# A change to a kernel

A Trainium2 kernel in Tile. Each change is traced through the code before it is run; then its result is given, and at the end why.

## The inputs

From the reference program:

~~~python
D_MODEL = 1024
BATCH = 1
SEQ = 2048
DEPTH = 1
D_MIX = 2 * D_MODEL
D_ATT = D_MIX // 2
D_MLSTM = D_MIX - D_ATT
ATT_HEADS = 8
ATT_HEAD_DIM = D_ATT // ATT_HEADS
DILATED_PATTERNS = ((128, 1), (512, 4), (2048, 16))
MLSTM_HEADS = 4
MLSTM_HEAD_DIM = D_MLSTM // MLSTM_HEADS
QKV_BLOCK = 4
CONV_WIDTH = 4
MLSTM_CHUNK = 64
NORM_EPS = 1e-6
D_IN = 4 * D_ATT + 3 * D_MLSTM
kernel_name = "hybrid_dilated_attn_mlstm_block"
_drawn_inputs = setup_inputs
def setup_inputs(seed: int = 0) -> dict:
    key = jax.random.key(seed)
    ks = jax.random.split(key, 14)
    f32 = jnp.float32
    nrm = lambda k, shape, scale: jax.random.normal(k, shape, f32) * scale
    nblk = D_MLSTM // QKV_BLOCK
    return {
        "x": nrm(ks[0], (BATCH, SEQ, D_MODEL), 1.0),
        "norm_g": 1.0 + nrm(ks[1], (DEPTH, D_MODEL), 0.02),
        "w_in": nrm(ks[2], (DEPTH, D_MODEL, D_IN), D_MODEL ** -0.5),
        "conv_w": nrm(ks[3], (DEPTH, CONV_WIDTH, D_MLSTM), CONV_WIDTH ** -0.5),
        "conv_b": nrm(ks[4], (DEPTH, D_MLSTM), 0.02),
        "w_qm": nrm(ks[5], (DEPTH, nblk, QKV_BLOCK, QKV_BLOCK), QKV_BLOCK ** -0.5),
        "w_km": nrm(ks[6], (DEPTH, nblk, QKV_BLOCK, QKV_BLOCK), QKV_BLOCK ** -0.5),
        "w_vm": nrm(ks[7], (DEPTH, nblk, QKV_BLOCK, QKV_BLOCK), QKV_BLOCK ** -0.5),
        "w_if": nrm(ks[8], (DEPTH, 3 * D_MLSTM, 2 * MLSTM_HEADS), (3 * D_MLSTM) ** -0.5),
        "b_i": nrm(ks[9], (DEPTH, MLSTM_HEADS), 0.1),
        "b_f": jnp.linspace(3.0, 6.0, MLSTM_HEADS, dtype=f32)[None] + nrm(ks[10], (DEPTH, MLSTM_HEADS), 0.1),
        "hn_g": 1.0 + nrm(ks[11], (DEPTH, D_MLSTM), 0.02),
        "w_out": nrm(ks[12], (DEPTH, D_MIX, D_MODEL), D_MIX ** -0.5),
        "final_g": 1.0 + nrm(ks[13], (D_MODEL,), 0.02),
    }
def setup_inputs(seed=0):
    import zlib
    import numpy as np
    out = dict(_drawn_inputs(seed))
    spreads = {}
    factors = {'norm_g': 2.957, 'conv_b': 4.993, 'b_i': 200.0, 'hn_g': 67.446, 'final_g': 20.414}
    for name, (base, spread) in spreads.items():
        noise = np.random.default_rng([zlib.crc32(name.encode()), seed]).standard_normal(out[name].shape)
        drawn = base * np.exp(spread * noise) if base else spread * noise
        out[name] = __import__('jax').numpy.asarray(drawn.astype(out[name].dtype))
    for name, factor in factors.items():
        out[name] = (out[name] * factor).astype(out[name].dtype)
    return out
~~~

## The kernel

This version passes the check below. Parts that the changes do not touch are left out, as marked.

~~~python
import math
from contextlib import ExitStack
import concourse.bass as bass
import concourse.tile as tile
from concourse import mybir
from concourse._compat import with_exitstack
F32 = mybir.dt.float32
F32R = mybir.dt.float32r
BF16 = mybir.dt.bfloat16
AF = mybir.ActivationFunctionType
ALU = mybir.AluOpType
PSUM = bass.MemoryType.PSUM
DRAM = bass.MemoryType.DRAM
T = 2048
D = 1024
KT = D // 128
AH = 8
MH = 4
NB = T // 128
EPS = 1e-6
BIG = 1e30
@with_exitstack
# ... lines 23 to 40 left out
):
    nc = tc.nc
    f = lambda ap: ap.bitcast(F32)
    const = ctx.enter_context(tc.tile_pool(name="const", bufs=1))
    dram = ctx.enter_context(tc.tile_pool(name="dram", bufs=1, space=DRAM))
    def dtile(name, shape):
        return dram.tile(shape, F32, name=name)
# ... lines 48 to 56 left out
    o_d = dtile("o_d", [T, D])
    mls_d = dtile("mls_d", [NB, 2, 128, 512])
    st_d = [dtile(f"st_d{h}", [64, 128]) for h in range(AH)]
    wm_d = [dtile(f"wm_d{h}", [2, 2, T]) for h in range(AH)]
# ... lines 61 to 64 left out
    sc = const.tile([128, 160], F32, name="sc")
    nc.scalar.dma_start(sc, shape_c)
    ng = const.tile([128, KT], F32, name="ng")
# ... lines 68 to 70 left out
    def rsqrt(pool, v, n):
        y = pool.tile([128, n], F32, name=f"rs_y{n}", bufs=2)
        t = pool.tile([128, n], F32, name=f"rs_t{n}", bufs=2)
        yi = y.bitcast(mybir.dt.int32)
        nc.vector.tensor_scalar(yi, v.bitcast(mybir.dt.int32), 1, None, op0=ALU.logical_shift_right)
        nc.vector.tensor_scalar(yi, yi, -1.0, float(0x5F3759DF), op0=ALU.mult, op1=ALU.add)
        for c in (3.0, 12.0, 768.0):
# ... lines 78 to 84 left out
        return y
    def split(hi, lo, raw):
        nc.scalar.activation(hi, raw, AF.Copy)
        nc.vector.tensor_tensor(lo, raw, f(hi), ALU.subtract)
    hg = const.tile([128, KT], F32, name="hg")
    halo = const.tile([128, KT, 3], F32, name="halo")
    bif = const.tile([64, 2], F32, name="bif")
    gcol = const.tile([128, 3, 64], F32, name="gcol")
    decb = const.tile([128, 64], F32, name="decb")
    ph = ExitStack()
    wpool = ph.enter_context(tc.tile_pool(name="wpool", bufs=1))
    hx = ExitStack()
    hpool = hx.enter_context(tc.tile_pool(name="hpool", bufs=1))
    ps1 = hx.enter_context(tc.tile_pool(name="ps1", bufs=1, space=PSUM))
    px = ExitStack()
    xpool = px.enter_context(tc.tile_pool(name="xpool", bufs=1, side="right"))
    G = xpool.tile([128, KT, 128], F32, name="G")
    Wv = xpool.tile([128, KT, 128], F32, name="Wv")
    weff = xpool.tile([128, 2, KT, 32], F32, name="weff")
    cw = xpool.tile([128, KT, 4], F32, name="cw")
    cb = xpool.tile([128, KT], F32, name="cb")
    def scratch(tag, bufs=1):
        return xpool.tile([128, 512], F32, name=tag, bufs=bufs)
    def aux():
        return ps1.tile([128, 512], F32, name="aux")
    def htile(m, part, dtype=F32R):
        return hpool.tile([128, 4, 512], dtype, name=f"h{m}{part}")
    A_OPS = {2: ("21", 1, "22"), 4: ("22", 0, None), 1: ("11", 1, "22"), 3: ("11", 0, None),
             5: ("11", 1, "12"), 6: ("21", -1, "11"), 7: ("12", -1, "22")}
    B_OPS = {2: ("11", 0, None), 4: ("21", -1, "11"), 1: ("11", 1, "22"), 3: ("12", -1, "22"),
             5: ("22", 0, None), 6: ("11", 1, "12"), 7: ("21", 1, "22")}
    ORDER = (2, 4, 1, 3, 5, 6, 7)
    H = {}
    def build(hi, lo, s, a, sign, b, eng=nc.vector):
        if sign:
            eng.tensor_tensor(s, a, b, ALU.add if sign > 0 else ALU.subtract)
        else:
            s = a
        split(hi, lo, s)
    def norm_first():
        hw = {}
        xt = []
        st = steps[0]
        def load_x(g):
            for i in range(4):
                if i % 2 == 0:
                    two = htile((3, 7)[g], "hl"[i // 2], F32).rearrange("p (b a) c -> p b (a c)", b=2)
                r0 = g * 512 + i * 128
                nc.sync.dma_start(two[:, i % 2], x[r0:r0 + 128, :])
                xt.append(two[:, i % 2])
        def squares(g):
            ss = xpool.tile([128, 4], F32, name=f"sx{g}")
            for i in range(4):
                jk = scratch("xc", 2).bitcast(BF16)
                nc.scalar.activation(jk, xt[4 * g + i], AF.Square, accum_out=ss[:, i:i + 1])
            return ss
        def inverse(ss):
            nc.vector.tensor_scalar(ss, ss, 1.0 / D, EPS, op0=ALU.mult, op1=ALU.add)
            return rsqrt(xpool, ss, 4)
        def scale(g, rs, n):
            for i in range(4):
                xs = xt[4 * g + i][:, n * 512:(n + 1) * 512]
                nc.vector.tensor_scalar(xs, xs, rs[:, i:i + 1], None, op0=ALU.mult)
        def flips(g, n):
            for k in range(4 * n, 4 * n + 4):
                ps = aux() if k % 2 else ps1.tile([128, 512], F32, name="gate")
                for i in range(4):
                    nc.tensor.transpose(ps[:, i * 128:(i + 1) * 128], xt[g * 4 + i][:, k * 128:(k + 1) * 128], ident)
                yield k % 4, ps, ng[:, k:k + 1]
        def flip_to(raw, g, n):
            for k, ps, gain in flips(g, n):
                nc.scalar.activation(raw[:, k], ps, AF.Copy, scale=gain)
        def combine(m, ks=range(4), eng=nc.gpsimd):
            a, sign, b = B_OPS[m]
            if m not in H:
                H[m] = (htile(m, "h"), htile(m, "l"))
            hi, lo = H[m]
            for k in ks:
                build(hi[:, k], lo[:, k], scratch("th", 2), hw[a][:, k], sign, hw[b][:, k] if b else None, eng)
# ... lines 164 to 173 left out
        for k, ps, gain in flips(0, 0):
            nc.scalar.activation(hw["11"][:, k], ps, AF.Copy, scale=gain)
            split(hi[:, k], lo[:, k], hw["11"][:, k])
            if k == 1:
                build_to(1)
# ... lines 179 to 186 left out
        hw["22"] = wpool.tile([128, 2, 1027], F32, name="o1", bufs=2).rearrange(
# ... lines 188 to 200 left out
    def norm_later():
        raw_tag = {"11": "vm", "21": "qm", "12": "y"}
        for b in range(4):
            raw = {}
            for g in range(2):
                r0 = 1024 + g * 512 + b * 128
                xh = [scratch("xc", 2) for _ in range(2)]
                ss = xpool.tile([128, 2], F32, name="ss2", bufs=2)
# ... lines 209 to 212 left out
                v1 = xpool.tile([128, 1], F32, name="ss1", bufs=2)
# ... lines 214 to 219 left out
                for i in range(2):
# ... lines 221 to 224 left out
                    raw[n] = ps1.tile([128, 512], F32, name="gate") if n == "22" else scratch(raw_tag[n])
                    nc.vector.tensor_tensor(raw[n].rearrange("p (k t) -> p k t", k=4), ps.rearrange("p (k t) -> p k t", k=4),
                                            ng[:, 4 * i:4 * i + 4, None].to_broadcast([128, 4, 128]), ALU.mult)
                    yield
            for m, (p, sign, q) in B_OPS.items():
                s = raw[p]
                if sign:
                    s = scratch("th", 2)
                    nc.vector.tensor_tensor(s, raw[p], raw[q], ALU.add if sign > 0 else ALU.subtract)
                elif p == "22":
                    s = scratch("th", 2)
                    nc.scalar.activation(s, raw[p], AF.Copy)
                nc.sync.dma_start(s_d[m - 1, :, :, b * 128:(b + 1) * 128].rearrange("k p t -> p k t"),
                                  s.rearrange("p (k t) -> p k t", k=4))
                yield
    def h_reload():
# ... lines 241 to 243 left out
        def load(n):
            if n < len(todo):
                m, k = todo[n]
                got[n] = scratch(tags[n % 5], 2 if n % 5 in (0, 3) else 1)
                nc.sync.dma_start(got[n], s_d[m - 1, k])
# ... lines 249 to 251 left out
        for n, (m, k) in enumerate(todo):
            if k == 0:
                hi, lo = htile(m, "h"), htile(m, "l")
                H[m] = (hi, lo)
            split(hi[:, k], lo[:, k], got.pop(n))
            load(n + 5)
            if k == 3:
                yield
    def prep_weights():
# ... lines 261 to 272 left out
        nc.vector.tensor_tensor(prod, a.rearrange("p (i g d) -> p i g d", g=8, d=4),
                                wm[:, 0:16, None, :].to_broadcast([128, 16, 8, 4]), ALU.mult)
        nc.vector.tensor_reduce(dots.rearrange("p i e g -> p (i e) g"), prod, axis=mybir.AxisListType.X, op=ALU.add)
        nc.vector.tensor_tensor(both, dots[:, 0], dots[:, 1], ALU.add)
        nc.vector.tensor_scalar(weff[:, 0, :, 0:8], both, 0.5, None, op0=ALU.mult)
        nc.vector.tensor_tensor(prod[:, 0:8], b[:, 0:256].rearrange("p (e g d) -> p e g d", g=8, d=4),
                                wm[:, 16:24, None, :].to_broadcast([128, 8, 8, 4]), ALU.mult)
        nc.vector.tensor_reduce(weff[:, 1, :, 0:8], prod[:, 0:8], axis=mybir.AxisListType.X, op=ALU.add)
        prod = y[:, 256:384].rearrange("p (e c d) -> p e c d", c=4, d=4)
        nc.vector.tensor_tensor(prod, b[:, 256:384].rearrange("p (e c d) -> p e c d", c=4, d=4),
                                wm[:, 0:8, None, :].to_broadcast([128, 8, 4, 4]), ALU.mult)
        nc.vector.tensor_reduce(g4, prod, axis=mybir.AxisListType.X, op=ALU.add)
        nc.vector.tensor_scalar(g4, g4, 1.0 / 64.0, None, op0=ALU.mult)
        nc.vector.tensor_tensor(G.rearrange("p e (n c) -> p e n c", c=4), g4[:, :, None, :].to_broadcast([128, KT, 32, 4]), bk, ALU.mult)
# ... lines 287 to 291 left out
    QUAD = {"q": 0, "k": 2, "v": 4, "z": 6, "x": 8, "o": 10, "m": 12}
    Wraw = {}
    Wop = {}
    O = {}
    def load_raw(st, blocks=("21", "22", "11", "12")):
        hf, kind, j = st
        for n in blocks:
            t = wpool.tile([128, 4, 256], F32, name=f"w{n}")
            nc.sync.dma_start(t, w_in[QUAD[kind] + j, int(n[1]) - 1, int(n[0]) - 1].rearrange("p (k c) -> p k c", k=4))
            Wraw[n] = t
    def w_build(m):
        a, sign, b = A_OPS[m]
        hi = wpool.tile([128, 4, 256], F32R, name="whi", bufs=3)
        lo = wpool.tile([128, 4, 256], F32R, name="wlo", bufs=3)
        s = wpool.tile([128, 4, 256], F32, name="ws") if sign else None
        build(hi, lo, s, Wraw[a], sign, Wraw[b] if b else None)
        return hi, lo
    PS = {}
    def mm(out, lhsT, rhs, start, stop):
        nc.tensor.matmul(out, lhsT, rhs, start=start, stop=stop, skip_group_check=True)
    def product(st, m):
        kind = st[1]
        if m in (2, 1, 3, 5):
            PS[m] = ps1.tile([128, 2, 512], F32, name="pb", bufs=2)
        elif m == 4:
            PS[m] = ps1.tile([128, 2, 512], F32, name="pa")
        ps = PS[{6: 3, 7: 4}.get(m, m)]
        first = m < 6
        wh, wl = Wop.pop((st, m))
        hh, hl = H[m]
        if kind in "vo":
            for b in range(4):
                s = slice(b * 128, (b + 1) * 128)
                od = ps[:, b // 2, (b % 2) * 256:(b % 2 + 1) * 256]
                for k in range(4):
                    mm(od, hh[:, k, s], wh[:, k, :], first and k == 0 and b % 2 == 0, False)
                    mm(od, hl[:, k, s], wh[:, k, :], False, False)
                    mm(od, hh[:, k, s], wl[:, k, :], False, k == 3)
                yield
        else:
            for c in range(2):
                s = slice(c * 128, (c + 1) * 128)
                for k in range(4):
                    mm(ps[:, c], wh[:, k, s], hh[:, k, :], first and k == 0, False)
                    mm(ps[:, c], wh[:, k, s], hl[:, k, :], False, False)
                    mm(ps[:, c], wl[:, k, s], hh[:, k, :], False, k == 3)
                    if k % 2:
                        yield
    def new_out(st, c):
        hf, kind, j = st
        o = wpool.tile([128, 2, 1027], F32, name=f"o{c}", bufs=1 + c)
        O[st, c] = o
        if kind == "x":
            for i in range(2):
                if hf == 0:
                    nc.vector.memset(o[:, i, 0:3], 0.0)
                else:
                    nc.vector.tensor_copy(o[:, i, 0:3], halo[:, 4 * j + 2 * c + i, :])
    def view(st, c, g):
        o = O[st, c]
        if st[1] in "vo":
            return o.rearrange("p a b -> p (a b)")[:, g * 1024:(g + 1) * 1024].rearrange("p (a b) -> p a b", a=2)
        if st[1] == "k":
            return o[:, :, 3:].rearrange("p a (r q) -> p a r q", r=4)[:, :, :, g * 128:(g + 1) * 128]
        return o[:, :, 3 + g * 512:3 + (g + 1) * 512]
    def evac(st, m):
        def order(ps):
            return ps.rearrange("p a (j r) -> p a r j", r=4) if st[1] == "k" else ps
        def cp(dst, ps):
            nc.scalar.activation(dst, order(ps), AF.Copy)
        def tt(dst, ps, sign, src, op=ALU.add):
            ps = order(ps)
            if sign < 0:
                nc.vector.tensor_tensor(dst, src, ps, ALU.subtract)
            else:
                nc.vector.tensor_tensor(dst, ps, src, op)
        if m == 2:
            new_out(st, 1)
            cp(view(st, 1, 0), PS[2])
        elif m == 1:
            new_out(st, 0)
            tt(view(st, 1, 1), PS[1], 1, view(st, 1, 0), ALU.subtract)
            cp(view(st, 0, 0), PS[1])
            tt(view(st, 1, 0), PS[4], 1, view(st, 1, 0))
        elif m == 3:
            cp(view(st, 0, 1), PS[3])
        elif m == 5:
            tt(view(st, 0, 1), PS[5], 1, view(st, 0, 1))
            tt(view(st, 0, 0), PS[5], -1, view(st, 0, 0))
        elif m == 6:
            tt(view(st, 1, 1), PS[3], 1, view(st, 1, 1))
        elif m == 7:
            tt(view(st, 0, 0), PS[4], 1, view(st, 0, 0))
    def residues(t):
        return t.rearrange("p (r q) -> p r q", r=4)
    def chunks(t, e, c, n):
        return t[c:c + n, e // 4, :, e % 4 * 128:e % 4 * 128 + 128].rearrange("c p t -> p c t")
    def silu2(dst, th, src):
        nc.scalar.activation(th, src, AF.Tanh, scale=0.5)
        nc.vector.scalar_tensor_tensor(dst, th, 1.0, src, op0=ALU.add, op1=ALU.mult)
    def post(st, c):
        hf, kind, j = st
        o = O.pop((st, c))
        tk = slice(hf * 1024, (hf + 1) * 1024)
        e0 = 4 * j + 2 * c
        if kind in "vo":
# ... lines 398 to 405 left out
            yield
        elif kind in "qkzm":
            if kind in "zm":
                for i in range(2):
# ... lines 410 to 416 left out
            if kind == "m":
                for i in range(2):
                    nc.sync.dma_start(chunks(zm_d, e0 + i, hf * 8, 8), o[:, i, 3:].rearrange("p (c t) -> p c t", c=8))
            elif kind == "k":
                for i in range(2):
                    nc.sync.dma_start(residues(dst[e0 + i])[:, :, hf * 256:(hf + 1) * 256],
# ... lines 423 to 426 left out
        else:
            if hf == 0:
                nc.vector.tensor_copy(halo[:, e0:e0 + 2, :], o[:, :, 1024:1027])
            for i in range(2):
# ... lines 431 to 457 left out
                for g in range(2):
# ... lines 459 to 463 left out
                    yield
                first = c == 0 and i == 0
                final = c == 1 and i == 1
                if first:
                    PS["g"] = ps1.tile([128, 512], F32, name="gate")
# ... lines 469 to 550 left out
    def q_load(d, g):
        nc.sync.dma_start(f(qt)[:, g], q_d[d["h"]][:, g * 512:(g + 1) * 512])
    def k_load(pool, h):
        d = {"h": h, "k": pool.tile([128, T], F32R, name="k"), "bl": pool.tile([128, 1024], F32, name="bl")}
        bl = d["bl"]
        nc.sync.dma_start(f(d["k"]), k_d[h])
        nc.sync.dma_start(bl[:, 256:768], alibi_c[h][:, 256:768])
        nc.sync.dma_start(bl[:, 768:1024], alibi_c[h][:, 0:256])
        nc.gpsimd.tensor_copy(bl[:, 0:256].rearrange("p (b r j) -> p b r j", b=2, r=4),
                              bl[:, 768:1024].rearrange("p (b j r) -> p b r j", b=2, r=4))
        return d
    def qk_split(d, g):
        qr = d["qr", g] = by_r[-1]
        c = -1.0 / math.sqrt(128.0)
        hi, lo = qhi[:, g % 2], qt[:, g]
        nc.scalar.activation(hi, f(lo), AF.Copy, scale=c)
        nc.vector.scalar_tensor_tensor(lo, f(lo), c, f(hi), op0=ALU.mult, op1=ALU.subtract)
        for i, t in enumerate((hi, lo)):
            nc.gpsimd.tensor_copy(residues(qr[:, i, g % 2]), t.rearrange("p (j r) -> p r j", r=4))
        hi, lo = (residues(d[n])[:, :, g * 128:(g + 1) * 128] for n in ("kh", "k"))
        nc.scalar.activation(hi, f(lo), AF.Copy)
        nc.vector.tensor_tensor(lo, f(lo), f(hi), ALU.subtract)
# ... lines 573 to 578 left out
    def build_to(n):
        while built[0] < min(n, len(stream)):
            st, m = stream[built[0]]
            Wop[st, m] = w_build(m)
            built[0] += 1
            if m == 7 and built[0] > 7 or built[0] == 7:
                if built[0] < len(stream):
                    load_raw(stream[built[0]][0])
    def run_post(n):
        while n and todo:
            try:
                next(todo[0])
                n -= 1
            except StopIteration:
                todo.pop(0)
    KO = ()
    def keep_order(start, engines):
        last = {}
        for ins in nc.cur_bb.bb.instructions[start:]:
            if ins.engine in engines:
                if ins.engine in last:
                    tc.add_manual_dep(ins, last[ins.engine].name, mybir.DependencyInfo(
                        mybir.DependencyClass.NoSync, mybir.DependencyReason.DATA), reason="issue order")
                last[ins.engine] = ins
    nf = norm_first()
    begin = len(nc.cur_bb.bb.instructions)
    reload = h_reload()
    for i, (st, m) in enumerate(stream):
# ... lines 607 to 610 left out
        build_to(i + 3 if i > 3 else 0)
        if i == 7 * len(kinds) - 7:
            next(reload)
        for _ in product(st, m):
            run_post(1 if i > 10 else 0)
        evac(st, m)
        if i == 3:
            keep_order(begin, KO)
        if st == steps[len(kinds) - 1]:
            next(reload)
        if i % 7 == 6:
            todo += [post(st, 0), post(st, 1)]
        if st == steps[-5] and m == ORDER[-1]:
            todo.append(gates())
        if st == steps[-2] and m == ORDER[0]:
# ... lines 626 to 628 left out
            pre = prex.enter_context(tc.tile_pool(name="pre", bufs=1, side="right"))
            qt = pre.tile([128, 4, 512], F32R, name="q")
            qhi = pre.tile([128, 2, 512], F32R, name="qh")
# ... lines 632 to 636 left out
    pm = px.enter_context(tc.tile_pool(name="pm", bufs=2, space=PSUM))
    pq = px.enter_context(tc.tile_pool(name="pq", bufs=2, space=PSUM))
    pt = px.enter_context(tc.tile_pool(name="pt", bufs=2, space=PSUM))
    pu = px.enter_context(tc.tile_pool(name="pu", bufs=2, space=PSUM))
    def head_tiles(at, d):
# ... lines 642 to 644 left out
        for n, shape, bufs in (("vn", [128, 16, 128], 2), ("vc", [128, 16, 128], 2), ("zs", [128, T], 1)):
            d[n] = at.tile(shape, F32, name=n, bufs=bufs)
# ... lines 647 to 654 left out
        d["st"] = at.tile([128, 64], F32, name="st", bufs=2)
        d["oL"] = at.tile([128, T], F32, name="oL", bufs=2)
        d["oR"] = at.tile([128, T], F32, name="oR", bufs=2)
        return d
    def qk(at, d, u):
        R, b = u
        g, r = b // 4, b % 4
        kh, kl, bl, st = d["kh"], d["k"], d["bl"], d["st"]
        ps = pq.tile([128, 512], F32, name="pq")
# ... lines 664 to 673 left out
        def keys(t):
            k = ks(t)
            if n == 128:
                k = k[:, None] if R else k
                k = k.to_broadcast([k.shape[0], 2, *k.shape[2:]])
            return k
        qhr, qlr = (d["qr", g][:, i, g % 2] for i in range(2))
        qh, ql = (t[:, r * 128:(r + 1) * 128] for t in ((qhr, qlr) if R else (qhi[:, g % 2], qt[:, g])))
# ... lines 682 to 685 left out
        s = at.tile([128, 512], F32, name="s", bufs=3)
# ... lines 687 to 691 left out
    def flip(at, d, u, s, n):
        R, b = u
        pp = pt.tile([128, 512], F32, name="pt")
        for i in range(n // 128):
            nc.tensor.transpose(pp[:, i * 128:(i + 1) * 128], s[:, i * 128:(i + 1) * 128], ident)
        p = at.tile([128, 512], F32, name="p", bufs=3)
        if R and n < 384:
            nc.vector.tensor_copy(p[:, :n], pp[:, :n])
        else:
            nc.scalar.activation(p[:, :n], pp[:, :n], AF.Copy)
        return p
    def pv(d, u, p, n):
        R, b = u
        i = b % 4
        if i == 0:
            d["op", R] = pm.tile([128, 512], F32, name="pm")
# ... lines 708 to 719 left out
    def head_stats(at, d):
        h = d["h"]
        ps = pt.tile([128, 512], F32, name="pt")
        nc.tensor.transpose(ps[:64, :128], d["st"], ident)
        sr = at.tile([128, 512], F32, name="s", bufs=3)[:64, :128]
# ... lines 725 to 728 left out
        sL = at.tile([64, 2, 32], F32, name="sL")
        sR = at.tile([64, 2, 32], F32, name="sR")
# ... lines 731 to 736 left out
        w = at.tile([64, 2, 32], F32, name="w")
        m = at.tile([64, 32], F32, name="m")
# ... lines 739 to 748 left out
        wp = at.tile([64, 2, 2, 32], F32R, name="wp")
# ... lines 750 to 753 left out
        wr = d["wr"] = at.tile([8, 1024], F32R, name="wr", bufs=1)
        nc.sync.dma_start(f(wr), wm_d[h].rearrange("a q (b t) -> (a q b) t", b=2))
    def spread(d, n, q):
        pw = pt.tile([128, 512], F32, name="pt")
        nc.tensor.matmul(pw, sel[:, 2 * q + n // 2], d["wr"][:, n % 2 * 512:n % 2 * 512 + 512], start=True, stop=True)
        return residues(pw)
    def head_merge(at, d):
        h = d["h"]
        oL, oR, zs = d["oL"], d["oR"], d["zs"]
# ... lines 763 to 779 left out
    def attention(at):
# ... lines 781 to 786 left out
        D_ = {}
        S_ = {}
        P_ = {}
        for i in range(len(units) + 3):
            if i < len(units):
                h, u = units[i]
                if i == 0:
                    by_r.append(at.tile([128, 2, 2, 512], F32R, name="oL", bufs=2))
                    kh = at.tile([128, T], F32R, name="oR", bufs=2)
# ... lines 796 to 798 left out
                S_[i] = qk(at, D_[h], u)
            if 0 <= i - 2 < len(units):
                h, u = units[i - 2]
                s, n = S_[i - 2]
                P_[i - 2] = flip(at, D_[h], u, s, n)
            if i >= 3:
                h, u = units[i - 3]
                pv(D_[h], u, P_.pop(i - 3), S_.pop(i - 3)[1])
            if i < len(units):
                h, (R, b) = units[i]
                if R and b % 4 == qlag and h + 1 < AH:
                    if b == qlag:
                        D_[h + 1] = k_load(at if h % 2 == 0 else pre, h + 1)
                    if b >= 4:
                        q_load(D_[h + 1], b // 4 - 1)
                if not R and b == qlag and h:
                    q_load(D_[h], 3)
                if R and b == 11 and h + 1 < AH:
                    head_tiles(at, D_[h + 1])
                    D_[h + 1]["kh"] = (at, ax[0])[h % 2].tile([128, T], F32R, name="kh")
                if R and b % 4 == slag:
                    if b < 12:
                        qk_split(D_[h], b // 4 + 1)
                    elif h + 1 < AH:
                        qk_split(D_[h + 1], 0)
            if i % 32 == 3 and i > 31:
                stats = head_stats(at, D_[i // 32 - 1])
                next(stats)
            if i % 32 == 9 and i > 31:
                next(stats, None)
            if i % 32 == 4 and i > 31:
                merges.append(head_merge(at, D_[i // 32 - 1]))
            if merges and i % 32 >= 14 and next(merges[0], "end") == "end":
                merges.pop(0)
            yield
        stats = head_stats(at, D_[AH - 1])
# ... lines 835 to 842 left out
    def mlstm(mp):
        C = mp.tile([128, KT, 257], F32, name="C")
        V = [mp.tile([128, 2, 257], F32, name=f"v{n}") for n in range(2)]
        for v in V:
            nc.gpsimd.memset(v[:, :, 256:257], 1.0)
        L = {}
        SM = {}
        HM = {}
        def load(c, p):
            cs = slice(c * 128, (c + 1) * 128)
            nb = mp.tile([128, 2, 2, 128], F32, name="nb", bufs=2)
# ... lines 854 to 856 left out
            q = mp.tile([128, 4, 128], F32, name="q", bufs=2)
            nc.sync.dma_start(q.rearrange("p e t -> p (e t)"), qm_d[c, p])
            xc = mp.tile([128, 4, 128], F32, name="xc", bufs=2)
# ... lines 860 to 862 left out
            ot = mp.tile([128, 512], F32, name="ot", bufs=2)
            nc.sync.dma_start(ot, o_d[cs, p * 512:(p + 1) * 512])
            L[c, p] = [v, q, xc, nb, ot]
        def prepare(c, p):
            q, nb = L[c, p][1], L[c, p][3]
            E = mp.tile([128, 2, 128], F32, name="E", bufs=2)
            nc.gpsimd.affine_select(E, nb[:, :, 0, :], pattern=[[0, 2], [1, 128]], compare_op=ALU.is_ge,
                                    fill=-BIG, base=0, channel_multiplier=-1)
            qs = mp.tile([128, 4, 128], F32, name="qs", bufs=2)
            if c:
                nc.gpsimd.tensor_tensor(qs.rearrange("p (i e) t -> p i e t", e=2), q.rearrange("p (i e) t -> p i e t", e=2),
                                        nb[:, :, 1, None, :].to_broadcast([128, 2, 2, 128]), ALU.mult)
            L[c, p] += [E, qs]
        def unit(c, p, nxt):
            v, q, xc, nb, ot, E, qs = L.pop((c, p))
            sm = SM[c]
            for i in range(2):
# ... lines 880 to 882 left out
            ps = pt.tile([128, 512], F32, name="pt").rearrange("p (i t) -> p i t", i=4)
# ... lines 884 to 887 left out
            yield
            if nxt:
                load(*nxt)
            if c < NB - 1:
                ps = pt.tile([128, 512], F32, name="pt").rearrange("p (i t) -> p i t", i=4)
                for i in range(4):
                    nc.tensor.transpose(ps[:, i, :], xc[:, i, :], ident)
                kw = mp.tile([128, 4, 128], F32, name="kw")
                for i in range(2):
                    j = (2 * p + i) * 16 + c
                    nc.scalar.activation(kw[:, 2 * i:2 * i + 2, :], ps[:, 2 * i:2 * i + 2, :], AF.Copy,
                                         scale=gcol[:, 1, j:j + 1])
            yield
            hm = mp.tile([128, 2, 256], F32, name="hm", bufs=4)
            HM[c, p] = hm
            for i in range(2):
                j = (2 * p + i) * 16 + c
                u = pu.tile([128, 512], F32, name="pu")
                nc.tensor.matmul(u[:, 0:257], E[:, i], v[:, i], start=True, stop=c == 0)
                if c:
                    for e in range(2):
                        nc.tensor.matmul(u[:, 0:257], qs[:, 2 * i + e, :], C[:, 4 * p + 2 * i + e, :], start=False, stop=e == 1)
                nc.vector.scalar_tensor_tensor(hm[:, i], ot[:, i * 256:(i + 1) * 256], 1.0, u[:, 0:256],
                                               op0=ALU.add, op1=ALU.mult, accum_out=sm[:, 0, 2 * p + i:2 * p + i + 1])
                dn = sm[:, 1, 2 * p + i:2 * p + i + 1]
                nc.vector.scalar_tensor_tensor(dn, u[:, 256:257], -1.0, gcol[:, 2, j:j + 1], op0=ALU.mult, op1=ALU.max)
                nc.vector.tensor_tensor(dn, dn, u[:, 256:257], ALU.max)
                yield
            for i in range(2):
                j = (2 * p + i) * 16 + c
                for e in range(2):
                    if c < NB - 1:
                        u = pu.tile([128, 512], F32, name="pu")
                        nc.tensor.matmul(u[:, 0:257], kw[:, 2 * i + e, :], v[:, i], start=True, stop=True)
                        ce = C[:, 4 * p + 2 * i + e, :]
                        if c:
                            nc.vector.scalar_tensor_tensor(ce, ce, decb[:, j:j + 1], u[:, 0:257], op0=ALU.mult, op1=ALU.add)
                        else:
                            nc.vector.tensor_copy(ce, u[:, 0:257])
                    if nxt and i == 1 and e == 0:
                        prepare(*nxt)
                    yield
        def norm(c):
            sm = SM[c]
            hms = [HM.pop((c, p)) for p in range(2)]
            zs = []
            for p in range(2):
                z = mp.tile([128, 4, 128], F32, name="z", bufs=2)
                nc.sync.dma_start(z.rearrange("p e t -> p (e t)"), zm_d[c, p])
                zs.append(z)
            nc.vector.reciprocal(sm[:, 1, :], sm[:, 1, :])
            nc.vector.tensor_scalar(sm[:, 1, :], sm[:, 1, :], 0.5, None, op0=ALU.mult)
            nc.vector.tensor_scalar(sm[:, 0, :], sm[:, 0, :], -1.0 / 256.0, None, op0=ALU.mult)
            for h in range(MH):
                jk = mp.tile([128, 256], BF16, name="jkm", bufs=2)
                nc.scalar.activation(jk, hms[h // 2][:, h % 2], AF.Square, bias=sm[:, 0, h:h + 1],
                                     accum_out=sm[:, 2, h:h + 1])
            yield
            nc.vector.tensor_tensor(sm[:, 3, :], sm[:, 1, :], sm[:, 1, :], ALU.mult)
            nc.vector.scalar_tensor_tensor(sm[:, 3, :], sm[:, 2, :], 1.0 / 256.0, sm[:, 3, :], op0=ALU.mult, op1=ALU.mult)
            nc.vector.tensor_scalar(sm[:, 3, :], sm[:, 3, :], EPS, None, op0=ALU.add)
            rs = rsqrt(mp, sm[:, 3, :], 4)
            nc.vector.tensor_tensor(sm[:, 3, :], rs, sm[:, 1, :], ALU.mult)
            yield
            for h in range(MH):
                hm = hms[h // 2][:, h % 2]
                nc.vector.tensor_scalar(hm, hm, sm[:, 0, h:h + 1], sm[:, 3, h:h + 1], op0=ALU.add, op1=ALU.mult)
            yield
            for p in range(2):
                ps = pt.tile([128, 512], F32, name="pt").rearrange("p (i t) -> p i t", i=4)
                for i in range(4):
                    nc.tensor.transpose(ps[:, i, :], hms[p][:, i // 2, (i % 2) * 128:(i % 2 + 1) * 128], ident)
                nc.vector.tensor_tensor(zs[p], zs[p], ps, ALU.mult)
                yield
                yield
                nc.sync.dma_start(mls_d[c, p], zs[p].rearrange("p e t -> p (e t)"))
        load(0, 0)
        prepare(0, 0)
        tail = None
        for c in range(NB):
            SM[c] = mp.tile([128, 4, MH], F32, name="sm", bufs=2)
            for p in range(2):
                nxt = (c, 1) if p == 0 else (c + 1, 0)
                for n, _ in enumerate(unit(c, p, nxt if nxt[0] < NB else None)):
                    yield
                    if tail and n % 2:
                        if next(tail, "end") == "end":
                            tail = None
                        else:
                            yield
            for _ in tail or ():
                yield
            tail = norm(c)
        for _ in tail:
            yield
    def raw_tile():
        raws[0] += 1
        if raws[1] and raws[0] % 3 == 0:
            return pre.tile([128, 512], F32, name="qh")
        return woB.tile([128, 512], F32, name="wor", bufs=2)
    def att_tiles(b, i):
        if i == 0:
            pool, tag = ((pre, "q"), (ax[0], "qr"), (at, "kh"), (at, "k"))[mixes[0] % 4]
            mixes[0] += 1
            MIX[b] = pool.tile([128, 2, 2, 4, 128], F32R, name=tag)
        t = MIX[b]
        raw = raw_tile().rearrange("p (e t) -> p e t", e=4)
        nc.sync.dma_start(raw, att_d[4 * i:4 * i + 4, :, b * 128:(b + 1) * 128].rearrange("e p t -> p e t"))
        split(t[:, i, 0], t[:, i, 1], raw)
    def load_wo(e):
        pool, tag, bufs = ((at, "vn", 2), (at, "vc", 2), (ax[0], "kh", 1), (pre, "k", 1),
                           (at, "oL", 2), (at, "oR", 2), (at, "vn", 2), (at, "vc", 2))[e]
        t = pool.tile([128, 2, D], F32R, name=tag, bufs=bufs)
        for n in range(2):
            c = slice(n * 512, (n + 1) * 512)
            raw = raw_tile()
            nc.sync.dma_start(raw, w_out[e * 128:(e + 1) * 128, c])
            split(t[:, 0, c], t[:, 1, c], raw)
            yield
        wo[e] = t
    def early():
        raw = {}
        W = {}
        M = {}
        def w_get(n, e):
            raw["w", n, e] = woB.tile([128, 512], F32, name="wor", bufs=2)
            nc.sync.dma_start(raw["w", n, e], w_out[(KT + e) * 128:(KT + e + 1) * 128, n * 512:(n + 1) * 512])
        def w_split(n, e):
            t = W[n, e] = woB.tile([128, 2, 512], F32R, name=f"we{e}")
            split(t[:, 0], t[:, 1], raw.pop(("w", n, e)))
        def m_get(n, b, i):
            raw["m", n, b, i] = woB.tile([128, 512], F32, name="wor", bufs=2)
            nc.sync.dma_start(raw["m", n, b, i], mls_d[b, i])
        def m_split(n, b, i):
            t = M[n, b, i] = woB.tile([128, 2, 4, 128], F32R, name="me", bufs=3)
            split(t[:, 0], t[:, 1], raw.pop(("m", n, b, i)).rearrange("p (e t) -> p e t", e=4))
        def x_get(n, b):
            raw["x", n, b] = woB.tile([128, 512], F32, name="xe", bufs=2)
            nc.sync.dma_start(raw["x", n, b], x[b * 128:(b + 1) * 128, n * 512:(n + 1) * 512])
        seq = [(n, b) for n in range(2) for b in range(NB)]
        late = None
        w_get(0, 0)
        m_get(0, 0, 0)
        w_split(0, 0)
        m_split(0, 0, 0)
        yield 0
        for e in range(1, 8):
            w_get(0, e)
            if e == 4:
                m_get(0, 0, 1)
                w_split(0, e)
                m_split(0, 0, 1)
            else:
                w_split(0, e)
            if e % 2:
                yield 0
        for s, (n, b) in enumerate(seq):
            nxt = seq[s + 1] if s + 1 < len(seq) else None
            swap = nxt and nxt[0] != n
            x_get(n, b)
            acc = pu.tile([128, 512], F32, name="pu")
            for e in range(8):
                i, j = e // 4, e % 4
                w, m = W[n, e], M[n, b, i]
                nc.tensor.matmul(acc, m[:, 0, j], w[:, 0], start=e == 0, stop=False)
                nc.tensor.matmul(acc, m[:, 1, j], w[:, 0], start=False, stop=False)
                nc.tensor.matmul(acc, m[:, 0, j], w[:, 1], start=False, stop=e == 7)
                yield 1
                if e == 0 and late:
                    nc.sync.dma_start(y_d[late[1] * 128:(late[1] + 1) * 128, late[0] * 512:(late[0] + 1) * 512], late[2])
                    late = None
                if swap:
                    if e in (1, 2):
                        w_get(1, e - 1)
                    if e >= 5:
                        w_split(1, e - 5)
                        w_get(1, e - 3)
                elif nxt:
                    if e in (0, 3):
                        m_get(*nxt, e // 3)
                    if e == 4:
                        m_split(*nxt, 0)
            xr = raw.pop(("x", n, b))
            nc.vector.tensor_tensor(xr, xr, acc, ALU.add)
            late = (n, b, xr)
            if swap:
                for e in range(3, 8):
                    w_split(1, e)
                    if e < 6:
                        w_get(1, e + 2)
                    elif e < 8:
                        m_get(*nxt, e - 6)
                    yield 0
                m_split(*nxt, 0)
                m_split(*nxt, 1)
                yield 0
            elif nxt:
                m_split(*nxt, 1)
        nc.sync.dma_start(y_d[late[1] * 128:(late[1] + 1) * 128, late[0] * 512:(late[0] + 1) * 512], late[2])
    def out_acc():
        pool, tag = ((pq, "pq"), (pm, "pm"), (pu, "pu"), (pt, "pt"))[accs[0] // 2 % 4]
        accs[0] += 1
        return pool.tile([128, 512], F32, name=tag)
    def out_mm(pss, b, e, ns=(0, 1)):
        m = MIX[b]
        i, j = e // 4, e % 4
        for n in ns:
            cols = slice(n * 512, (n + 1) * 512)
            nc.tensor.matmul(pss[n], m[:, i, 0, j], wo[e][:, 0, cols], start=e == 0, stop=False)
            nc.tensor.matmul(pss[n], m[:, i, 1, j], wo[e][:, 0, cols], start=False, stop=False)
            nc.tensor.matmul(pss[n], m[:, i, 0, j], wo[e][:, 1, cols], start=False, stop=e == KT - 1)
    def out_fin(pss, b):
        xr = at.tile([128, 2, D], F32, name="zs")[:, 0] if b % 2 == 0 else at.tile([128, D], F32, name="wr")
        nc.sync.dma_start(xr, y_d[b * 128:(b + 1) * 128, :])
        s2 = at.tile([128, 2], F32, name="s2", bufs=2)
        for n in range(2):
            cols = slice(n * 512, (n + 1) * 512)
            nc.vector.tensor_tensor(xr[:, cols], xr[:, cols], pss[n], ALU.add)
            jk = at.tile([128, 512], F32, name="s", bufs=3)
            nc.scalar.activation(jk, xr[:, cols], AF.Square, accum_out=s2[:, n:n + 1])
        out_norm(xr, s2, b)
    def out_norm(xr, s2, b, scaled=None):
        ss = at.tile([128, 1], F32, name="ss", bufs=2)
        nc.vector.tensor_tensor(ss, s2[:, 0:1], s2[:, 1:2], ALU.add)
        nc.vector.tensor_scalar(ss, ss, 1.0 / D, EPS, op0=ALU.mult, op1=ALU.add)
        rs = rsqrt(at, ss, 1)
        for n in range(2):
            cols = slice(n * 512, (n + 1) * 512)
            if n == scaled:
                nc.scalar.activation(xr[:, cols], xr[:, cols], AF.Copy, scale=rs)
            else:
                nc.vector.scalar_tensor_tensor(xr[:, cols], xr[:, cols], rs, fg[n], op0=ALU.mult, op1=ALU.mult)
            nc.sync.dma_start(out[b * 128:(b + 1) * 128, cols], xr[:, cols])
    def out_last(pss, b):
        xr = at.tile([128, 2, D], F32, name="zs")[:, 0] if b % 2 == 0 else at.tile([128, D], F32, name="wr")
        nc.sync.dma_start(xr, y_d[b * 128:(b + 1) * 128, :])
        s2 = at.tile([128, 2], F32, name="s2", bufs=2)
        for n in range(2):
            cols = slice(n * 512, (n + 1) * 512)
            for e in range(KT):
                out_mm(pss, b, e, (n,))
            nc.vector.tensor_tensor(xr[:, cols], xr[:, cols], pss[n], ALU.add)
            jk = at.tile([128, 512], F32, name="s", bufs=3)
            nc.scalar.activation(jk, xr[:, cols], AF.Square, accum_out=s2[:, n:n + 1])
            if n == 0:
                nc.vector.tensor_tensor(xr[:, cols], xr[:, cols], fg[0], ALU.mult)
        out_norm(xr, s2, b, 0)
    MIX = {}
    wo = {}
    mixes = [0]
    accs = [0]
    raws = [0, False]
    acc = {}
    total, done, start, end, lag = 16 * 25, 0, 18, 180, 3
    at = prex.enter_context(tc.tile_pool(name="at", bufs=1, side="right"))
    ax = []
    by_r = []
    sel = at.tile([8, 4, 128], F32R, name="sel")
    nc.vector.tensor_tensor(sel, ident[:8, 0:4, None].to_broadcast([8, 4, 128]),
                            ident[:8, 4:8, None].to_broadcast([8, 4, 128]), ALU.add)
    work = attention(at)
    for i in range(start):
        next(work)
        run_post(1)
    run_post(1000)
    ph.close()
    ax.append(ctx.enter_context(tc.tile_pool(name="ax", bufs=1)))
    by_r.append(ax[0].tile([128, 2, 2, 512], F32R, name="qr"))
    with tc.tile_pool(name="mp", bufs=1) as mp:
        side = mlstm(mp)
        for i in range(start, end):
            next(work)
            while done < total * (i + 1 - start) // (end - start) and next(side, "end") != "end":
                done += 1
        for _ in side:
            pass
        for i in range(lag):
            next(work)
    woB = ctx.enter_context(tc.tile_pool(name="woB", bufs=1))
    extra = early()
    loads = [g for e in range(4) for g in (load_wo(e),)]
    owed = 0.0
    i = end + lag
    for _ in work:
        owed += 2.6 if i < 259 else 2.0
        while owed >= 1.0:
            owed -= 1.0
            if next(extra, 1) == 0:
                owed = 0.0
        if i >= 230 and loads and next(loads[0], "end") == "end":
            loads.pop(0)
        i += 1
    loads += [load_wo(e) for e in range(4, 8)]
    raws[1] = True
    fg = [pool.tile([128, 512], F32, name="bl") for pool in (pre, at)]
    for n in range(2):
        nc.sync.dma_start(fg[n], final_g[:, n * 512:(n + 1) * 512].to_broadcast([128, 512]))
    for _ in extra:
        if loads and next(loads[0], "end") == "end":
            loads.pop(0)
    for g in loads:
        for _ in g:
            pass
    for b in range(4):
        att_tiles(b, 0)
        acc[b] = [out_acc() for _ in range(2)]
        for e in range(4):
            out_mm(acc[b], b, e)
    for b in range(NB):
        if b >= 4:
            att_tiles(b, 0)
            acc[b] = [out_acc() for _ in range(2)]
        att_tiles(b, 1)
        if b == NB - 1:
            out_last(acc[b], b)
            break
        for e in range(4 if b < 4 else 0, KT):
            out_mm(acc[b], b, e)
        out_fin(acc[b], b)
    prex.close()
    px.close()
def _shape_constants():
    import numpy as np
    sc = np.zeros((128, 160), np.float32)
    sc[:, :128] = np.eye(128)
    sc[:, 128:] = np.arange(128)[:, None] // 4 == np.arange(32)[None]
    q = np.arange(128)[:, None]
    dist_l = 128 + q - np.arange(256)[None]
    ok_l = (dist_l >= 0) & (dist_l <= 128)
    col = np.arange(512)[None]
    dist_r = 512 * (3 - col // 128) + 4 * (q - col % 128)
    mult = ((dist_r <= 512).astype(np.int64) + ((q - col) % 4 == 0)) * (dist_r >= 0)
    al = np.zeros((AH, 128, 768), np.float32)
    for h in range(AH):
        slope = 2.0 ** (-8.0 * (h + 1) / AH)
        al[h, :, :256] = np.where(ok_l, slope * dist_l, BIG)
        al[h, :, 256:] = np.where(mult > 0, slope * dist_r - np.log(np.maximum(mult, 1)), BIG)
    return sc, al
def kernel(**inputs):
    import numpy as np
    import concourse.bacc as _bacc
    from concourse.bass_utils import run_bass_kernel_spmd as _run
    a = {k: np.asarray(v) for k, v in inputs.items()}
    c = np.ascontiguousarray
    w = a["w_in"][0].reshape(2, 4, 128, 14, 2, 256).transpose(3, 0, 4, 2, 1, 5)
    wm = np.stack([a[n][0].reshape(KT, 128, 4) for n in ("w_qm", "w_km", "w_vm")])
    wif = a["w_if"][0].reshape(3, KT, 32, 4, 8)
    sc, al = _shape_constants()
    arrays = {
        "x": c(a["x"][0]),
        "norm_g": c(a["norm_g"][0].reshape(KT, 128).T),
        "w_in": c(w.reshape(14, 2, 2, 128, D)),
        "conv_w": c(a["conv_w"][0].reshape(4, KT, 128).transpose(2, 1, 0)),
        "conv_b": c(a["conv_b"][0].reshape(KT, 128).T),
        "w_m": c(wm.transpose(2, 0, 1, 3).reshape(128, 96)),
        "w_km_r": c(np.repeat(a["w_km"][0].reshape(KT, 32, 16), 4, axis=1).transpose(1, 0, 2).reshape(128, 128)),
        "w_if_r": c(np.repeat(wif, 4, axis=2).transpose(2, 0, 1, 4, 3).reshape(128, 768)),
        "b_if": c(np.stack([np.repeat(a["b_i"][0], NB), np.repeat(a["b_f"][0], NB)], axis=1)),
        "hn_g": c(a["hn_g"][0].reshape(KT, 128).T),
        "w_out": c(a["w_out"][0]),
        "final_g": c(a["final_g"][None]),
        "shape_c": sc,
        "alibi_c": al,
    }
    nc = _bacc.Bacc("TRN2", target_bir_lowering=False, num_devices=1)
    args = [nc.dram_tensor(f"in_{n}", v.shape, mybir.dt.from_np(v.dtype), kind="ExternalInput").ap()
            for n, v in arrays.items()]
    args.append(nc.dram_tensor("out_0", (T, D), F32, kind="ExternalOutput").ap())
    with tile.TileContext(nc) as tc:
        kernel_body(tc, *args)
    r = _run(nc, [{f"in_{n}": v for n, v in arrays.items()}], core_ids=[0])
    return r.results[0]["out_0"].reshape(1, T, D)
~~~

## The check

Each version is built for the chip and then run in the instruction-level simulator with its race detector on. The run must end, and the outputs must be finite and agree with the reference within bounds. A version can fail by a data race, a semaphore race, a deadlock, NaN or inf, wrong values, a read of memory that it has not written, or a refusal by the build. The simulator fills memory that was never written with NaN and refuses most reads of bytes that still belong to an earlier tile. Tile gives a tile its slot at its first write; tiles of one tag take their slots in the order in which the code first writes them, while other ready work may be reordered; a deadlock over slots is found when the kernel is built. The race detector takes semaphore waits and drains, with what follows from them, as order. Queue order serves between TensorE's matmuls and transposes, except in the row-tile case below; on another engine it does not order a compute instruction's write after an earlier compute instruction's read, whatever the distance. It also counts as data races, when nothing orders them, two engines on one PSUM bank and 32-partition quadrant, reads included; two matmuls from different row tiles of one tiling mode into one bank and quadrant; and two Pool instructions in which different Q7 cores both read or both write the same 16 partitions, the cores being counted from each operand's start partition. A wait on an engine's compute instruction covers its earlier compute instructions. Most reads of SBUF or PSUM bytes last written under another tensor's name are refused, padding included.

## Change 1, to the kernel above

~~~diff
--- before.py
+++ after.py
@@ -1145,6 +1145,7 @@
     sel = at.tile([8, 4, 128], F32R, name="sel")
     nc.vector.tensor_tensor(sel, ident[:8, 0:4, None].to_broadcast([8, 4, 128]),
                             ident[:8, 4:8, None].to_broadcast([8, 4, 128]), ALU.add)
+    begin2 = len(nc.cur_bb.bb.instructions)
     work = attention(at)
     for i in range(start):
         next(work)
@@ -1204,6 +1205,7 @@
         for e in range(4 if b < 4 else 0, KT):
             out_mm(acc[b], b, e)
         out_fin(acc[b], b)
+    keep_order(begin2, (mybir.EngineType.Activation,))
     prex.close()
     px.close()
 def _shape_constants():
~~~

### Trace

1. Hunk by hunk.
 - Hunk 1 adds `begin2 = len(nc.cur_bb.bb.instructions)` after the `sel` write. It is an index only.
 - Hunk 2 adds `keep_order(begin2, (mybir.EngineType.Activation,))` after the last `out_last`, before `prex.close()`. It touches no buffer, bank or shape. It gives every ScalarE instruction traced after `begin2` a NoSync edge to the previous one.

2. What the helper does. The old call `keep_order(begin, KO)` has `KO = ()`, so it adds no edge. The new call makes each ACT instruction follow its predecessor in code order, through attention, mLSTM, `early`, `load_wo` and the output. The edges carry no data and move no bytes. Values and memory contents therefore cannot change; only the schedule can.

3. Question: can code order on ACT be impossible? Tile grants a slot at first write, in code order within a tag. If every tile's slot is free by its first write in code order, all constraints point forward and no cycle exists. A cycle needs a tile first written while all `bufs` slots of its tag are held, with a holder's release behind a later ACT instruction, and with an earlier ACT instruction needing the new tile.

4. Attention tags. `s` has `bufs=3`: `qk` at i, `flip` at i+2, so three are live at most in the loop. `p` is written by `flip` and read one trip later, so it fits. `kh` alternates `(at, ax[0])[h % 2]`, so its previous user is two heads back. `zs` has one slot and is named in `head_tiles` before the earlier head's merge, but its writer and readers are in left-out lines; nothing is concluded there.

5. mLSTM tags. `hm` has `bufs=4`: two for c and two held for `norm(c-1)`, and `for _ in tail or ()` drains the latter before the next c. `kw` (one slot) is last read at the end of its own `unit`. `nb`, `q`, `xc`, `ot`, `E` and `qs` hold current and next, two slots. The visible order is feasible there.

6. Tag `wor` in `woB`, `bufs=2`. `early` writes it in `w_get` and `m_get`, and releases it in `w_split` and `m_split`. `load_wo` also takes it through `raw_tile()` (`raws[1]` is False throughout the `for _ in work` loop, so always `wor` there). Its DMA and `split` both come before its `yield`. So a load traced while `early` holds two raws makes a third. Does that happen?

7. Count by hand. i starts at 183. `early` yields 0 five times (first, then e=1,3,5,7), each clearing `owed`: i=183 to 187. From i=188, yields of 1 total floor(2.6·(i−187)), eight per s.
 - i=230: 111 yields, s=13, e=6. Only the second `m_get` is outstanding; `load_wo(0)` makes two. Fits.
 - i=231: 114, s=14, e=1. One outstanding, fits.
 - i=232: 117, s=14, e=4. Two outstanding, but this call ends generator 0 and loads nothing.
 - i=233: 119, e=6, one outstanding. i=234: 122, s=15, e=1, none outstanding. i=235: 124, only an end.
 - i=236: 127, s=15, e=6. This is a `swap` trip.

8. State at i=236. `if e in (1, 2): w_get(1, e - 1)` fetched w0 and w1. At e=5, `w_split(1, 0)` and `w_get(1, 2)` ran. Outstanding are w1 and w2, two of two slots. Now `load_wo(2)` takes its first step: `raw_tile()` gives C, a DMA into C, then `split(..., raw)`, whose first line is `nc.scalar.activation(hi, raw, AF.Copy)`. Only after that does `early` resume and trace `w_split(1, 1)`, whose ACT copy reads w1.

9. Follow it. C's DMA needs a slot. w0's slot went to w2, which comes earlier in code. w1 is released only after the ACT copy and the subtract of `w_split(1, 1)`; w2 only after `w_split(1, 2)`, later still. The new edges put C's ACT copy ahead of both. C's copy waits for C's DMA, the DMA waits for w1's release, and that release waits for an ACT copy chained behind C's copy. That is a cycle. Before the change, `w_split(1, 1)` could be scheduled ahead of C's copy, which opened it.

10. Sensitivity. The fraction at i=236 is 0.4, so float rounding does not move the count. `units` is left out, but `i < 259` and 32 units per head over 8 heads agree that `work` is still running.

11. Weighing. No new access exists, so races, NaN and wrong values have no source. The `wor` cycle holds on every schedule that honours the edges, and slot deadlocks are found at build. The forecast is a deadlock.

Verdict before the run: it deadlocks (chance of passing: 4 in 100).

### Result

The version deadlocked.

~~~text
DeadlockException: Deadlock detected!
Tile qh_18704 (needed by I-18705, InstDMACopy from kernel.py::1004) is waiting for a slot of tag 'qh' (without tag= or offset=, a tile's tag is its name) of pool 'pre' (bufs=1); all of that tag's slots are held by qh_9184.
Tile bl_18697 (needed by I-18699, InstDMACopy from kernel.py::1185) is waiting for a slot of tag 'bl' (without tag= or offset=, a tile's tag is its name) of pool 'at' (bufs=1); all of that tag's slots are held by bl_16306.
Tile zs_16984 (needed by I-16993, InstDMACopy from kernel.py::654) is waiting for a slot of tag 'zs' (without tag= or offset=, a tile's tag is its name) of pool 'at' (bufs=1); all of that tag's slots are held by zs_15994.
Tile wor_17676 (needed by I-17677, InstDMACopy from kernel.py::1004) is waiting for a slot of tag 'wor' (without tag= or offset=, a tile's tag is its name) of pool 'woB' (bufs=2); all of that tag's slots are held by wor_17641, wor_17670.
Tile xe_18048 (needed by I-18049, InstDMACopy from kernel.py::1026) is waiting for a slot of tag 'xe' (without tag= or offset=, a tile's tag is its name) of pool 'woB' (bufs=2); all of that tag's slots are held by xe_17860, xe_17957.
If the tiles on a line above must be live at the same time, raise bufs= for their tag or give some of them another tag.
  line 1258, in kernel: with tile.TileContext(nc) as tc:
~~~

## Trying a fix

Steps 8 and 9 found it: wor_17676 at line 1004 is the third raw, and wor_17641 and wor_17670 hold both slots. Loads need slots that no later ACT copy frees; xe fits, also under `for _ in extra`. A third wor slot looks too large for SBUF.

~~~diff
--- before.py
+++ after.py
@@ -985,5 +985,5 @@
         if raws[1] and raws[0] % 3 == 0:
             return pre.tile([128, 512], F32, name="qh")
-        return woB.tile([128, 512], F32, name="wor", bufs=2)
+        return woB.tile([128, 512], F32, name="xe", bufs=2)
     def att_tiles(b, i):
         if i == 0:
~~~

Alone, `early` never holds more than two wor raws. In xe it holds the current x tile and, until e=0, `late`, whose output DMA needs no later ACT copy; one slot therefore always frees for a load. Shapes and space stay equal. The zs, bl, qh and xe waits look like followers of the wor cycle. The left-out tail of attention could still hide another cycle. Chance of passing: 85 in 100.

The patched version passed the check.

The run confirms the cure: the full ScalarE chain stays and the build finds no circle; a chip has not run the patched version. Raw tiles from `raw_tile` that used `wor` now share two `xe` slots with the x tiles, giving up separate buffering for them, also in the later loops and `att_tiles`. The claim that a third `wor` slot looks too large rests on an estimate that includes left-out lines, and no run tested it.

## Why change 1 failed

The deciding rule comes from the added `keep_order` call: with every Activation instruction chained in code order, a tile that an Activation instruction needs can be placed only if its slot is freed without that instruction or a later one in the chain. Before the change nothing chained these copies, so Tile could issue `w_split(1, 1)` ahead of the third raw tile's copy although the `wor` lines were the same.

On a chip. The build stops while the instructions are being ordered, so no program exists and nothing reaches a chip.

The trace in hindsight. Steps 7 to 9 decided it, and they hold. The message's three `wor` tiles agree with the count: after wor_17670 come its DMA, three matmuls and one tile() call, which leads to 17676 if each takes one number.

Step 4 left `zs` open over left-out lines. The earlier head's merge starts only after trip 236, so zs_16984 was likely a consequence, and the run bears this out: the patched version keeps the chain and leaves `zs`, `bl`, and `qh` as they were, yet it builds. No circle other than those over `wor` was therefore left for the build to find. Step 10 leaned on the left-out `units`; the stop at this spot supports it.

To carry over. When a change pins one engine to code order, check each shared slot tag, above all where two interleaved generators take tiles. If an instruction on that engine needs a tile whose slot is freed only through a later instruction on the same engine, the order closes a circle.
